# A change to a kernel

A Trainium2 kernel in raw Bass. Each change is traced through the code before it is run; then its result is given, and at the end why.

## The inputs

From the reference program:

~~~python
D_MODEL = 1024
BATCH = 1
SEQ = 1024
DEPTH = 1
A_HEADS = 4
A_QK_DIM = 64
A_WIDTH = A_HEADS * 2 * A_QK_DIM
Q_BLOCK = 128
N_BUCKETS = 32
MAX_DISTANCE = 128
B_HEADS = 4
B_HEAD_DIM = 64
B_WIDTH = B_HEADS * B_HEAD_DIM
B_DECAY_LORA = 64
B_AAA_LORA = 64
B_GATE_LORA = 128
B_LNX_EPS = 64e-5
C_GROUPS = 4
C_GROUP_DIM = 64
C_WIDTH = C_GROUPS * C_GROUP_DIM
CHUNK = 128
A_COLS = 3 * A_WIDTH
B_COLS = 3 * B_WIDTH + B_DECAY_LORA + B_AAA_LORA + B_GATE_LORA
C_COLS = 2 * C_WIDTH
IN_COLS = A_COLS + B_COLS + C_COLS
MIX_WIDTH = A_WIDTH + B_WIDTH + C_WIDTH
N_EXPERTS = 64
TOP_K = 8
N_GROUPS = 8
TOPK_GROUPS = 4
EXPERTS_PER_GROUP = N_EXPERTS // N_GROUPS
D_EXPERT = 256
D_SHARED = 256
ROUTED_SCALE = 2.5
EXPERT_BLOCK = 256
RMS_EPS = 1e-6
kernel_name = 'hybrid_diffattn_rwkv7_gmlp_moe_block'
~~~

The reference program's inputs, by name, type and shape:

~~~text
x: float32 [1, 1024, 1024]
c: float32 [1, 1024]
w_ada: float32 [1, 1024, 6144]
b_ada: float32 [1, 6144]
norm_pre_mix: float32 [1, 1024]
norm_post_mix: float32 [1, 1024]
norm_pre_ffn: float32 [1, 1024]
norm_post_ffn: float32 [1, 1024]
w_in: float32 [1, 1024, 3072]
w_out: float32 [1, 1024, 1024]
rel_bias_table: float32 [32, 4]
diff_lambda: float32 [1, 4, 64]
diff_subln: float32 [1, 128]
rwkv_mu: float32 [1, 1024]
rwkv_w0: float32 [1, 256]
rwkv_w2: float32 [1, 64, 256]
rwkv_a0: float32 [1, 256]
rwkv_a2: float32 [1, 64, 256]
rwkv_g2: float32 [1, 128, 256]
rwkv_k_k: float32 [1, 256]
rwkv_k_a: float32 [1, 256]
rwkv_r_k: float32 [1, 4, 64]
rwkv_lnx_g: float32 [1, 256]
rwkv_lnx_b: float32 [1, 256]
gmlp_ln_g: float32 [1, 256]
gmlp_ln_b: float32 [1, 256]
gmlp_w_s: float32 [1, 4, 128, 128]
gmlp_b_s: float32 [1, 4, 128]
router_w: float32 [1, 1024, 64]
router_bias: float32 [1, 64]
exp_w1: float32 [1, 64, 1024, 256]
exp_w3: float32 [1, 64, 1024, 256]
exp_w2: float32 [1, 64, 256, 1024]
shared_w1: float32 [1, 1024, 256]
shared_w3: float32 [1, 1024, 256]
shared_w2: float32 [1, 256, 1024]
~~~

## The kernel

This version passes the check below. Parts that the changes do not touch are left out, as marked.

~~~python
import concourse.bass as bass
from concourse import mybir
from contextlib import ExitStack
import math
import numpy as np
F32 = mybir.dt.float32
F32R = mybir.dt.float32r
ALU = mybir.AluOpType
ACT = mybir.ActivationFunctionType
AX = mybir.AxisListType
P = 128
D = 1024
# ... lines 13 to 18 left out
BH, BD = 4, 64
BW = BH * BD
CG, CD = 4, 64
CW = CG * CD
A_COLS, B_COLS = 3 * AW, 3 * BW + 64 + 64 + 128
# ... lines 24 to 33 left out
        self.eng, self.sem, self.n = eng, sem, 0
    def then(self, ins):
        self.n += 1
        ins.then_inc(self.sem, 1)
        self.eng.wait_ge(self.sem, self.n)
# ... lines 39 to 42 left out
def project(nc, io, dr, keep):
# ... lines 44 to 47 left out
    HALF = 2 * D
    GELU_AT = lambda t: 5 + 4 * t
    ADA_AT = [u for u in range(5, 6 * UNITS) if u % 5 in (0, 2, 4)][:2 * KC]
    with ExitStack() as ctx:
        sb = lambda n, s, dt=F32: ctx.enter_context(nc.sbuf_tensor(n, s, dt))
        spent = keep["spent"]
        def sem(n):
            spent.append(ctx.enter_context(nc.semaphore(n)))
            return spent[-1]
        hT = [sb(f"hT_{n}", [P, KC, S], F32R) for n in ("high", "low")]
# ... lines 58 to 68 left out
        e_col, cond, one = sb("e_col", [P, KC]), sb("cond", [P, KC]), sb("one_col", [P, 1])
        scale, shift = sb("scale_col", [P, KC]), sb("shift_col", [P, KC])
        mod, modT = sb("mod_col", [P, 4 * KC]), sb("mod_rows", [4 * KC, P])
        xs, st = sb("x_stats", [P, 3, NT]), sb("z_stats", [P, 5])
        bank = [ctx.enter_context(nc.psum_tensor(f"pbank{n}", [P, BANK], F32)) for n in range(8)]
# ... lines 74 to 111 left out
        def _(sp):
# ... lines 113 to 116 left out
            for k in range(KC):
                sp.dma_start(ada_first[k], io["w_ada"][0][k * P:(k + 1) * P, 0:HALF]).then_inc(ada_in[k], 16)
# ... lines 119 to 136 left out
            def store_yc(t):
                sp.wait_ge(yc_ready, t + 1)
                sp.dma_start(dr["ymix"][t * P:(t + 1) * P, AW + BW:D], yc[:]).then_inc(yc_out, 16)
# ... lines 140 to 152 left out
            sp.dma_start(dr["rows"][0, HALF:].rearrange("(n p) -> n p", p=P), modT[:]).then_inc(rows_out, 16)
# ... lines 154 to 157 left out
            for h in range(AH):
                src = bass.AP(by_dist.tensor, h * P * 3 * P + P - 1, [[3 * P - 1, P], [1, 2 * P]])
                sp.dma_start(keep["bias"][:, h, :], src).then_inc(bias_in, 16)
# ... lines 161 to 166 left out
        def _(pool):
            pool.wait_ge(x_mm, KC)
            for n in range(2 * KC):
# ... lines 170 to 172 left out
                pool.dma_start(ada_slot[n % 2], io["w_ada"][0][r * P:(r + 1) * P, HALF * (1 + n // KC):HALF * (2 + n // KC)]).then_inc(slot_in[n % 2], 16)
        @block.scalar
        def _(act):
# ... lines 176 to 178 left out
            act.activation(e_col[:], e_col[:], ACT.Exp, scale=-1.0).then_inc(c_exp, 1)
# ... lines 180 to 182 left out
            for b in range(2):
# ... lines 184 to 188 left out
                act.activation(xs[:, 2, s], xs[:, 1, s], ACT.Exp, scale=-0.5).then_inc(x_rstd, 1)
                for k in range(KC):
# ... lines 191 to 194 left out
                    act.activation(hT[0][:, k, b * BANK:(b + 1) * BANK], at[:], ACT.Identity, scale=col, bias=add).then_inc(hT_high, 1)
                    if k % 2:
                        if b:
                            act.wait_ge(hT_low, k + 1)
                        act.activation(full[k // 2], at[:], ACT.Identity, scale=col, bias=add).then_inc(full_ready, 1)
# ... lines 200 to 224 left out
            for u in range(6 * UNITS):
# ... lines 226 to 232 left out
                if 0 <= t < NT and at == 0:
                    act.wait_ge(arg_ready, t + 1)
                    act.activation(zt[:], zt[:], ACT.Exp, scale=-1.0).then_inc(e_ready, 1)
                if 0 <= t < NT and at == 1:
# ... lines 237 to 239 left out
                    act.activation(st[:, 4:5], st[:, 3:4], ACT.Exp, scale=-0.5).then_inc(v_rstd, 1)
        @block.vector
        def _(dve):
            step = Steps(dve, dve_step)
            tt, ts, stt = dve.tensor_tensor, dve.tensor_scalar, dve.scalar_tensor_tensor
            dve.memset(one[:], 1.0).then_inc(ones_ready, 1)
# ... lines 246 to 267 left out
            stt(scale[:], scale[:], 1.0, cols[:, 48:56], ALU.add, ALU.mult).then_inc(mod_ready, 1)
            dve.wait_ge(mod_ready, 1)
            def low(g, i):
                dve.wait_ge(high_done, g * 4 + i + 1)
                tt(w_low[g % 2][:, pieces[i], :], w_raw[g % 2][:, pieces[i], :], w_high[g % 2][:, pieces[i], :], ALU.subtract).then_inc(low_done, 1)
            for b in range(2):
                dve.wait_ge(x_rstd, b + 1)
                for t in range(4 * b, 4 * b + 4):
                    ts(x[t], x[t], xs[:, 2, t:t + 1], None, ALU.mult).then_inc(xn_ready, 1)
                for k in range(KC):
# ... lines 278 to 285 left out
                    tt(hT[1][:, k, s], whole, hT[0][:, k, s], ALU.subtract).then_inc(hT_low, 1)
# ... lines 287 to 291 left out
            tt(w_sT[:], ps_m[:].rearrange("p (g n) -> p g n", g=CG), upper[:].unsqueeze(1).to_broadcast([P, CG, P]), ALU.mult).then_inc(wsT_done, 1)
            def gelu_arg(t):
# ... lines 294 to 297 left out
                ts(zt[:], zt[:], -80.0, None, ALU.max).then_inc(arg_ready, 1)
            def gelu(t):
# ... lines 300 to 305 left out
                step.then(ts(st[:, 1:2], st[:, 0:1], -1.0 / CW, None, ALU.mult))
                ts(v, v, st[:, 1:2], None, ALU.add).then_inc(var_in, 1)
            def normed(t):
                v = z[:, t, CW:2 * CW]
                dve.wait_ge(v_rstd, t + 1)
                step.then(stt(v, v, st[:, 4:5], ln_g[:], ALU.mult, ALU.mult))
                tt(v, v, ln_b[:], ALU.add).then_inc(v_ready, 1)
            def gate(t):
# ... lines 314 to 316 left out
                for g in range(CG):
                    c = slice(g * CD, (g + 1) * CD)
                    q = stt(yc[:, c], ps_s[:, c], b_s[:, g:g + 1], z[:, t, c], ALU.add, ALU.mult)
                q.then_inc(yc_ready, 1)
            for u in range(6 * UNITS):
                g, n = u // UNITS, u % UNITS
                if n % 2 == 1 and g < 5:
                    low(g + 1, n // 2)
# ... lines 325 to 344 left out
            dve.tensor_copy(table_b[:], table[:].unsqueeze(2).to_broadcast([N_BUCKETS + 1, AH, P])).then_inc(table_done, 1)
            def bias_of(h):
                dve.wait_ge(bias_mm, h + 1)
                step.then(dve.tensor_copy(st[:, 0:1], ps_s[:, 0:1]))
                ts(bias_rows[:, h, :], ps_s[:, 0:3 * P], st[:, 0:1], None, ALU.subtract).then_inc(bias_rows_ready, 1)
# ... lines 350 to 354 left out
            step.then(stt(m(2), m(2), 1.0, cols[:, 64:72], ALU.add, ALU.mult))
# ... lines 356 to 362 left out
        def _(pe):
# ... lines 364 to 367 left out
            def column_sums(part, ps, at):
                pe.wait_ge(ada_sum, (part + 1) * KC)
                for n in range(2 * KC):
                    q = mm(ps[:, at + n:at + n + 1], acc[part % 2][:, n * P:(n + 1) * P], one[:], start=True, stop=True)
# ... lines 372 to 440 left out
def attend(nc, io, dr, keep):
    with ExitStack() as ctx:
# ... lines 443 to 445 left out
        def sem(n):
            spent.append(ctx.enter_context(nc.semaphore(n)))
            return spent[-1]
        ident, qT, kT, v, bias = keep["ident"], keep["qT"], keep["kT"], keep["v"], keep["bias"]
        zero = sb("zero_row", [1, B_COLS])
# ... lines 451 to 462 left out
        consts_in, zero_done, lam_dot, lam_exp, dve_step, act_step = (sem(n) for n in (
            "att_consts_in", "zero_done", "lam_dot", "lam_exp", "att_dve_step", "att_act_step"))
# ... lines 465 to 467 left out
        mixed, before = keep["mixed"], keep["pb_before"]
# ... lines 469 to 475 left out
        def _(pool):
# ... lines 477 to 480 left out
            for c in range(2):
                pool.wait_ge(pb_first[c], 32)
                step.then(tt(before[c][:], before[c][:], mixed[c][:], ALU.subtract))
                step.then(tt(before[c][:], before[c][:], keep["rwkv"]["mu"][:], ALU.mult))
                step.then(tt(mixed[c][:], mixed[c][:], before[c][:], ALU.add))
        @block.sync
        def _(sp):
            sp.dma_start(lp[:], io["diff_lambda"].rearrange("l a b -> l (a b)").partition_broadcast(P)).then_inc(consts_in, 16)
            sp.dma_start(gain[:], io["diff_subln"][0:1, :].partition_broadcast(P)).then_inc(consts_in, 16)
# ... lines 490 to 496 stand in the diff
            for i, (h, n) in enumerate(ITEMS):
                sp.wait_ge(o_ready, i + 1)
# ... lines 499 to 502 left out
        def _(act):
            load_exp_and_ln(nc, act)
            step = Steps(act, act_step)
            def exponentials(i):
# ... lines 507 to 510 left out
                for m in range(2):
                    q = act.activation(p[i % 2][m][:, 0:L], ps_s[i % 2][:, m, 0:L], ACT.Exp, bias=st[i % 4][:, m:m + 1],
# ... lines 513 to 520 left out
            def stats(i):
                s = st[i % 4]
                act.wait_ge(o_mm, i + 1)
                act.activation(s[:, 5:6], s[:, 2:3], ACT.Square, scale=math.sqrt(RMS_EPS))
                step.then(act.activation(junk[:], ps_o[:, 0:P], ACT.Square, accum_out=s[:, 8:9]))
                step.then(act.activation(s[:, 9:10], s[:, 8:9], ACT.Ln, scale=1.0 / P, bias=s[:, 5:6]))
                act.activation(s[:, 10:11], s[:, 9:10], ACT.Exp, scale=-0.5).then_inc(o_rstd, 1)
            for r in range(N + 3):
# ... lines 529 to 536 left out
                if r == 0:
                    act.wait_ge(lam_dot, 1)
                    act.activation(lam[:, 2:4], lam[:, 0:2], ACT.Exp).then_inc(lam_exp, 1)
        @block.vector
# ... lines 541 to 549 stand in the diff
                w = min(L, 2 * P)
                dve.wait_ge(s_mm, i + 1)
# ... lines 552 to 554 left out
                step.then(tt(near, near, bias[:, h, 2 * P - w:2 * P].unsqueeze(1).to_broadcast([P, 2, w]), ALU.add))
                dve.tensor_reduce(st[i % 4][:, 0:2], ps_s[i % 2][:, :, 0:L], AX.X, ALU.max, negate=True).then_inc(s_max, 1)
            def lambdas():
# ... lines 558 to 562 left out
                step.then(ts(gain[:], gain[:], 1.0 - LAMBDA_INIT, None, ALU.mult))
                dve.wait_ge(lam_exp, 1)
                step.then(tt(lam[:, 0:1], lam[:, 3:4], lam[:, 2:3], ALU.subtract))
                step.then(ts(lam[:, 0:1], lam[:, 0:1], -LAMBDA_INIT, None, ALU.add))
            def combine(i):
# ... lines 568 to 572 left out
                step.then(stt(s[:, 4:5], s[:, 2:3], lam[:, 0:1], s[:, 4:5], ALU.mult, ALU.mult))
                stt(a[:, 0:L], p[i % 2][1][:, 0:L], s[:, 4:5], p[i % 2][0][:, 0:L], ALU.mult, ALU.add).then_inc(a_ready, 1)
            def normed(i):
# ... lines 576 to 578 left out
                stt(o[i % 2][:], ps_o[:, 0:P], st[i % 4][:, 10:11], gain[:], ALU.mult, ALU.mult).then_inc(o_ready, 1)
# ... lines 580 to 589 left out
        def _(pe):
            def scores(i):
# ... lines 592 to 595 left out
                for a in range(0, L, BANK):
                    z = min(a + BANK, L)
                    for m in range(2):
                        d = slice(m * AQK, (m + 1) * AQK)
# ... lines 600 to 628 left out
class Chunk:
    def __init__(self, sb, j):
# ... lines 631 to 637 stand in the diff
        self.gm = f("grams", BH, 4, P)
        self.D, self.DT, self.off, self.inv = (f(n, BH, P) for n in ("diag", "diagT", "off", "inv_diagT"))
        self.rhs = f("rhs", 2, BW)
        self.Us, self.taT, self.Sc = f("U", BW), f("taT", 2, P), f("state_mid", 2, 2, BD)
        self.ys, self.yq, self.yo = f("y", BW), f("y_sq", BW), f("y_out", BW)
def rwkv_constants(nc, io, dr, keep, sp):
    pr = lambda n: io[n][0:1, :].partition_broadcast(P)
    k = keep["rwkv"]
    for dst, src in ((k["mu"][:], pr("rwkv_mu")), (k["wa0"][:, 0:BW], pr("rwkv_w0")), (k["wa0"][:, BW:], pr("rwkv_a0")),
# ... lines 647 to 653 stand in the diff
def rwkv(nc, io, dr, keep):
    HALF = math.exp(-0.5)
    with ExitStack() as ctx:
# ... lines 657 to 659 left out
        def sem(n):
            spent.append(ctx.enter_context(nc.semaphore(n)))
            return spent[-1]
        bank = [ctx.enter_context(nc.psum_tensor(f"bank{n}", [P, BANK], F32)) for n in range(8)]
        ident = keep["ident"]
        mu, wa0, k_k, k_a, r_k, lnx_g, lnx_b, wa2, g2, mask4, masks, cum_m, halves_m = (keep["rwkv"][n] for n in (
            "mu", "wa0", "k_k", "k_a", "r_k", "lnx_g", "lnx_b", "wa2", "g2", "mask4", "masks", "cum_m", "halves_m"))
        chunk = [Chunk(sb, j) for j in range(2)]
        mixed = keep["mixed"]
        assert nc.sbuf_base <= MIXED_AT
        sb("p_mixed", [P, (MIXED_AT - nc.sbuf_base) // 4 + 4 * B_COLS])
        gate = [sb(f"gate{j}", [P, BW]) for j in range(4)]
        stat = [sb(f"per_head{j}", [P, 8, BH]) for j in range(3)]
        fact = [sb(f"state_factors{j}", [P, 4]) for j in range(3)]
        pow2, pow4, pow8 = (sb(n, [P, 2, 2, 2, P]) for n in ("pow2", "pow4", "pow8"))
        St, one = sb("state", [P, 2, BD]), sb("one", [P, 1])
        pb_in, y_out = ([sem(f"{n}{j}") for j in range(2)] for n in ("pb_in", "y_out"))
# ... lines 677 to 684 stand in the diff
        ta_mm, taT_ready, Sc_ready, U_mm, U_ready, state_mm, state_ready, Y_mm, y_copy, y_var, y_rstd, y_ready = (sem(n) for n in (
            "ta_mm", "taT_ready", "Sc_ready", "U_mm", "U_ready", "state_mm", "state_ready", "Y_mm", "y_copy", "y_var", "y_rstd", "y_ready"))
        rk_ready, bonus, vb_ready = sem("rk_ready"), sem("bonus"), sem("vb_ready")
        h3 = lambda x: x.rearrange("p (h d) -> p h d", h=BH)
        hc = lambda h: slice(h * BD, (h + 1) * BD)
        half = lambda h: slice(64 * (h % 2), 64 * (h % 2) + 64)
        bc = lambda col: col.unsqueeze(2).to_broadcast([P, BH, BD])
        mb = lambda n, heads=BH: masks[:, n, :].unsqueeze(1).to_broadcast([P, heads, P])
        ib = ident[:].unsqueeze(1).to_broadcast([P, BH, P])
        parity = lambda x, e: x.rearrange("p (a e) n -> p e a n", e=2)[:, e]
        pair = lambda x: x.rearrange("p (a n) -> p a n", a=2)
        heads = lambda e: slice(2 * e, 2 * e + 2)
        rhs_half = lambda w, e: w.rhs[:, :, e * P:(e + 1) * P].rearrange("p x (h d) -> p h x d", h=2)
        sums = lambda e: adds(e)[:, 0:2 * P].rearrange("p (h n) -> p h n", h=2)
# ... lines 699 to 701 left out
        v_of = lambda c, h: mixed[c % 4][:, 2 * BW + h * BD:2 * BW + (h + 1) * BD]
# ... lines 703 to 705 left out
        here = lambda c: 0 <= c < NT
        assert nc.sbuf_base <= YMIX_AT
# ... lines 708 to 714 stand in the diff
                sp.dma_start(dr["ymix"][c * P:(c + 1) * P, AW:AW + BW], chunk[c % 2].yo[:]).then_inc(y_out[c % 2], 16)
            for c in range(2, NT):
# ... lines 717 to 736 left out
        def _(pool):
# ... lines 738 to 742 left out
            def mix(c):
                w = chunk[c % 2]
                pool.wait_ge(pb_in[c % 2], c // 2 * 32)
                step.then(tt(w.prev[:], w.prev[:], w.cur[:], ALU.subtract))
# ... lines 747 to 751 left out
            def bonus_product(c):
                w = chunk[c % 2]
                pool.wait_ge(operands, c + 1)
                step.then(tt(w.rk[:], mixed[c % 4][:, 0:BW], w.k2[:], ALU.mult))
                tt(w.rk[:], w.rk[:], r_k[:], ALU.mult).then_inc(rk_ready, 1)
            def bonus_value(c):
                w = chunk[c % 2]
# ... lines 759 to 765 stand in the diff
                if here(c + 3):
                    mix(c + 3)
# ... lines 768 to 770 left out
        @block.scalar
        def _(act):
# ... lines 773 to 781 stand in the diff
                    act.wait_ge(inv_mm, at_mm(c, k, e))
                    if k in (2, 6):
# ... lines 784 to 792 left out
            def decay(c):
                w = chunk[c % 2]
                act.wait_ge(cum_mm, c + 1)
                act.wait_ge(cx_ready, c + 1)
                act.activation(w.dec[:, 0, :], bank[4][:, 0:BW], ACT.Exp)
                act.activation(w.dec[:, 1, :], bank[4][:, 0:BW], ACT.Exp, scale=-1.0)
                act.activation(w.dec[:, 2, :], w.cx[:], ACT.Exp)
                act.activation(fact[c % 3][:], bank[5][:, 0:4], ACT.Exp).then_inc(decays, 1)
            def kk_norm(c):
                s = stat[c % 3]
                act.wait_ge(kk_ss, c + 1)
                step.then(act.activation(s[:, 1, :], s[:, 0, :], ACT.Ln))
                act.activation(s[:, 2, :], s[:, 1, :], ACT.Exp, scale=-0.5).then_inc(kk_rstd, 1)
# ... lines 806 to 810 left out
            def copy_y(c):
# ... lines 812 to 814 left out
                act.copy(chunk[c % 2].ys[:], bank[7][:, 0:BW]).then_inc(y_copy, 1)
            def y_norm(c):
                s = stat[c % 3]
                act.wait_ge(y_var, c + 1)
                step.then(act.activation(s[:, 6, :], s[:, 5, :], ACT.Ln, scale=1.0 / BD, bias=keep["eps"][:, 2:3]))
# ... lines 820 to 826 stand in the diff
            def copy_gate(c):
                act.wait_ge(lora_mm, c + 1)
                if c >= 4:
                    act.wait_ge(y_ready, c - 3)
                act.copy(gate[c % 4][:], bank[7][:, 0:BW]).then_inc(g_ready, 1)
            def copy_X(c):
                act.wait_ge(X_mm, c + 1)
# ... lines 834 to 840 stand in the diff
                if here(c - 1):
                    copy_taT(c - 1)
# ... lines 843 to 873 left out
        def _(dve):
            step = Steps(dve, dve_step)
            tt, ts, stt = dve.tensor_tensor, dve.tensor_scalar, dve.scalar_tensor_tensor
            step.then(dve.memset(St[:], 0.0))
            step.then(dve.memset(one[:], 1.0))
# ... lines 879 to 887 left out
            def mix(c):
                w = chunk[c % 2]
                dve.wait_ge(pool_mix, c - 1)
                if c >= 4:
                    dve.wait_ge(Y_mm, c - 3)
                    dve.wait_ge(vb_ready, c - 3)
                tt(mixed[c % 4][:], w.prev[:], w.cur[:], ALU.add).then_inc(p_ready, 1)
            def lr_arguments(c):
                w, p = chunk[c % 2], mixed[c % 4]
                if c >= 2:
# ... lines 898 to 919 stand in the diff
                step.then(tt(w.tmp[:], w.kk[:], w.kk[:], ALU.mult))
                step.then(dve.tensor_reduce(s[:, 3, :], h3(w.tmp[:]), AX.X, ALU.add))
                ts(s[:, 0, :], s[:, 3, :], 1e-24, None, ALU.max).then_inc(kk_ss, 1)
# ... lines 923 to 929 stand in the diff
                    dve.wait_ge(rk_ready, c - 1)
                step.then(stt(w.k2[:], w.wa[:, BW:], -1.0, k_a[:], ALU.add, ALU.mult))
                step.then(stt(w.k2[:], w.k2[:], 1.0, p[:, BW:2 * BW], ALU.add, ALU.mult))
                dve.wait_ge(kk_rstd, c + 1)
                step.then(tt(h3(w.kk[:]), h3(w.kk[:]), bc(s[:, 2, :]), ALU.mult))
                step.then(tt(w.tmp[:], w.kk[:], w.wa[:, BW:], ALU.mult))
            def operand(c):
                w, p = chunk[c % 2], mixed[c % 4]
                dve.wait_ge(decays, c + 1)
# ... lines 939 to 942 left out
                stt(w.rhs[:, 0, :], w.kk[:], -1.0, w.dec[:, 2, :], ALU.mult, ALU.mult)
                tt(w.ops[:, 0, :], p[:, 0:BW], w.dec[:, 0, :], ALU.mult)
                tt(w.ops[:, 1, :], w.tmp[:], w.dec[:, 1, :], ALU.mult)
                tt(w.ops[:, 2, :], w.k2[:], w.dec[:, 1, :], ALU.mult).then_inc(operands, 1)
            def mask_grams(c, e):
# ... lines 948 to 951 left out
                for n in range(2):
                    q = tt(w.gm[:, 2 * e + n, :, :], bank[4 + n][:].rearrange("p (a n) -> p a n", a=4), mask4[:], ALU.mult)
                q.then_inc(masked, 1)
            def bonus_sum(c):
                dve.wait_ge(rk_ready, c + 1)
                dve.tensor_reduce(stat[c % 3][:, 4, :], h3(chunk[c % 2].rk[:]), AX.X, ALU.add).then_inc(bonus, 1)
# ... lines 958 to 969 left out
            def state_mid(c):
                f = fact[c % 3][:].rearrange("p (a b) -> p b a", b=2)[:, 0].unsqueeze(2).to_broadcast([P, 2, BD])
                Sc = chunk[c % 2].Sc
                dve.wait_ge(decays, c + 1)
# ... lines 974 to 980 left out
            def add_U(c):
                w = chunk[c % 2]
                dve.wait_ge(U_mm, c + 1)
                tt(w.Us[:], bank[6][:, 0:BW], w.rhs[:, 1, :], ALU.add).then_inc(U_ready, 1)
            def new_state(c):
                w = chunk[c % 2]
                f = fact[c % 3][:].rearrange("p (a b) -> p b a", b=2)[:, 1].unsqueeze(2).to_broadcast([P, 2, BD])
                dve.wait_ge(state_mm, c + 1)
                for e in range(2):
                    q = tt(St[half(e)], w.Sc[half(e), :, e, :], pair(bank[6][half(e), 2 * P:2 * P + 2 * BD]), ALU.add)
                step.then(q)
                tt(St[:], St[:], f, ALU.mult).then_inc(state_ready, 1)
            def y_centre(c):
# ... lines 994 to 1001 stand in the diff
                w, s = chunk[c % 2], stat[c % 3]
                dve.wait_ge(y_rstd, c + 1)
# ... lines 1004 to 1018 stand in the diff
                    kk_square(c + 1)
                if here(c - 2):
# ... lines 1021 to 1023 left out
                if here(c + 1):
                    cum_before(c + 1)
# ... lines 1026 to 1062 left out
        def _(pe):
            mm = pe.matmul
            pe.wait_ge(ready, 1)
            def inverse(c, k):
                w = chunk[c % 2]
                for e in range(2):
# ... lines 1069 to 1114 left out
                        else:
                            q = mm(s2, power(pow8, 0), rhs, start=True, stop=True)
# ... lines 1117 to 1128 stand in the diff
                pe.wait_ge(inv_add, at_add(c, 7, 1))
                if here(c + 1):
# ... lines 1131 to 1134 left out
            def U(c):
# ... lines 1136 to 1138 left out
                if here(c + 2):
                    pe.wait_ge(wa_ready, c + 3)
# ... lines 1141 to 1143 left out
            def state(c):
                w = chunk[c % 2]
                pe.wait_ge(U_ready, c + 1)
                for h in range(BH):
                    o = bank[6][half(h), 2 * P + (h // 2) * BD:2 * P + (h // 2 + 1) * BD]
# ... lines 1149 to 1160 left out
            def transpose_ops(c):
                w = chunk[c % 2]
                pe.wait_ge(operands, c + 1)
                for a in range(2):
                    for x in range(2):
                        o = slice((2 * a + x) * P, (2 * a + x + 1) * P)
# ... lines 1167 to 1188 left out
            def X(c):
# ... lines 1190 to 1194 left out
                for h in range(BH):
                    q = mm(bank[7][:, BW + h * BD:BW + (h + 1) * BD], w.gm[:, h, 2, :], v_of(c, h), start=True, stop=True)
                q.then_inc(X_mm, 1)
            def transpose_lr(c):
                w = chunk[c % 2]
                pe.wait_ge(lr_ready, c + 1)
                if here(c - 3):
                    pe.wait_ge(state_ready, c - 2)
                for n in range(2):
                    q = pe.transpose(bank[6][:, n * P:(n + 1) * P], w.lr[:, n * P:(n + 1) * P], ident[:])
                q.then_inc(lr_mm, 1)
            def lora(c):
                w = chunk[c % 2]
# ... lines 1208 to 1215 stand in the diff
                if here(c + 1):
                    cum(c + 1)
# ... lines 1218 to 1278 left out
def norm_route(nc, io, dr, keep):
    with ExitStack() as ctx:
        sb = lambda n, s, dt=F32: ctx.enter_context(nc.sbuf_tensor(n, s, dt))
        sem = lambda n: ctx.enter_context(nc.semaphore(n))
        cleared = keep["spent"]
        bank = [ctx.enter_context(nc.psum_tensor(f"rbank{n}", [P, BANK], F32)) for n in range(8)]
# ... lines 1285 to 1287 left out
        post, scale, shift = sb("post_scale", [P, D]), sb("scale2", [P, D]), sb("shift2", [P, D])
        e_bias = sb("router_bias", [P, E])
        ones, strict, before = sb("ones", [P, P]), sb("strict", [P, P]), sb("group_before", [P, NG, NG])
# ... lines 1291 to 1297 left out
        cnt, more, nblk, end, ind, nbc = sb("counts", [E, 1]), sb("more", [E, 8]), sb("n_blocks", [E, 1]), sb("end", [E, 1]), sb("ended", [E, NB]), sb("nbc", [E, P])
        row_f, row, list_rows = sb("list_row_f", [P, 1]), sb("list_row", [P, 1], mybir.dt.int32), sb("list_rows", [P, P])
        ps_a, ps_b, ps_c = lane[0].t0, lane[0].t1, lane[1].t0
        lists_out, lists_in, W_out = [sem(f"lists_out{j}") for j in range(2)], sem("lists_prefilled"), [sem(f"weights_out{j}") for j in range(2)]
        consts_in, weights_in, zero_done, zero_out, dve_step, act_step = (sem(n) for n in (
# ... lines 1303 to 1316 left out
        rows = lambda t: slice(t * P, (t + 1) * P)
# ... lines 1318 to 1320 left out
        def _(sp):
# ... lines 1322 to 1325 left out
            for dst, src in ((post[:], row_of(2)), (scale[:], row_of(4)), (shift[:], row_of(3)),
# ... lines 1327 to 1338 left out
            sp.wait_ge(zero_done, 1)
# ... lines 1340 to 1391 left out
        def _(act):
# ... lines 1393 to 1402 left out
            def y_norm(t):
# ... lines 1404 to 1409 left out
                act.activation(w.st[:, 4:5], w.st[:, 3:4], ACT.Exp, scale=-0.5).then_inc(rstd_done, 1)
            def x_norm(t):
# ... lines 1412 to 1415 left out
                act.activation(w.st[:, 7:8], w.st[:, 6:7], ACT.Exp, scale=-0.5).then_inc(rstd2_done, 1)
# ... lines 1417 to 1423 left out
            def shared_sig(t):
# ... lines 1425 to 1428 left out
                act.activation(w.sg[:], w.sg[:], ACT.Exp, scale=-1.0).then_inc(sig_done, 1)
            def score_exp(t):
                w = lane[t % 2]
                act.wait_ge(logit_done, t + 1)
                act.activation(w.sc[:], w.sc[:], ACT.Exp, scale=-1.0).then_inc(exp_done, 1)
# ... lines 1434 to 1460 left out
        def _(dve):
            step = Steps(dve, dve_step)
            tt, ts, stt = dve.tensor_tensor, dve.tensor_scalar, dve.scalar_tensor_tensor
            dve.memset(lane[0].ysh[:], 0.0).then_inc(zero_done, 1)
            step.then(dve.memset(seen[:], 0.0))
            def x_rows(t):
# ... lines 1467 to 1475 left out
                stt(w.x2[:, BANK:], w.p1[:], w.st[:, 4:5], post[:, BANK:], ALU.mult, ALU.mult).then_inc(xn_done, 1)
# ... lines 1477 to 1489 left out
            def shared_arg(t):
                w = lane[t % 2]
                dve.wait_ge(up_mm, t + 1)
                ts(w.sg[:], w.p1[:, 0:F], -80.0, None, ALU.max).then_inc(arg_done, 1)
# ... lines 1494 to 1506 left out
            def logits(t):
                w = lane[t % 2]
                dve.wait_ge(route_mm, t + 1)
                ts(w.sc[:], w.t1[:, 0:E], -80.0, None, ALU.max).then_inc(logit_done, 1)
            def select(t):
# ... lines 1512 to 1534 left out
                ts(w.sel[:], w.left[:], DROP, None, ALU.is_equal).then_inc(sel_done, 1)
# ... lines 1536 to 1543 left out
            def places(t):
# ... lines 1545 to 1552 left out
                ts(w.dest[:], w.top[:], -1.0, None, ALU.add).then_inc(pos_done, 1)
            def block_counts():
# ... lines 1555 to 1558 left out
                dve.tensor_copy(nbc[:], nblk[:].to_broadcast([E, P])).then_inc(sched_sums, 1)
            def block_ends():
                dve.wait_ge(sched_mm, 2)
                step.then(dve.tensor_copy(end[:], ps_b[0:E, 0:1]))
                ts(ind[:], iota_b[0:E, :], end[:], None, ALU.is_ge).then_inc(sched_ends, 1)
            def block_rows():
# ... lines 1565 to 1567 left out
                ts(row[:], row_f[:], float(E * LISTS), None, ALU.min).then_inc(row_ready, 1)
# ... lines 1569 to 1723 left out
def experts(nc, io, dr, keep):
    I32 = mybir.dt.int32
    DE = D + E
    with ExitStack() as ctx:
        sb = lambda n, s, dt=F32: ctx.enter_context(nc.sbuf_tensor(n, s, dt))
        sem = lambda n: ctx.enter_context(nc.semaphore(n))
# ... lines 1730 to 1734 left out
        w13_s = [[sb(f"w13_{n}{j}", [P, 2, KC, F], F32R) for n in ("high", "low")] for j in range(2)]
# ... lines 1736 to 1742 left out
        xT = [sb(f"xT_{n}", [P, KC, P], F32R) for n in ("high", "low")]
# ... lines 1744 to 1852 left out
        def _(dve):
# ... lines 1854 to 1857 left out
            def split_rest(n, par):
                w = entry(dve, 1, n, SLOTS - 1)
                for m, (which, k) in enumerate(PIECES):
                    dve.wait_ge(w_high, n * 4 + m + 1)
                    dve.tensor_tensor(w13_s[par][1][:, which, k], w13[:, bass.ds(w, 1), which, k].squeeze(1),
                                      w13_s[par][0][:, which, k], ALU.subtract).then_inc(w_low, 1)
            def x_rest(n, j):
                dve.wait_ge(x_copied, n + 1)
                dve.tensor_tensor(xT[1][:, 0:4, :], ps_x[0][:].rearrange("p (k n) -> p k n", k=4), xT[0][:, 0:4, :], ALU.subtract)
                dve.tensor_tensor(xT[1][:, 4:8, :], ps_x[1][:].rearrange("p (k n) -> p k n", k=4), xT[0][:, 4:8, :], ALU.subtract).then_inc(x_low, 1)
# ... lines 1868 to 1931 left out
def load_up(eng, io, keep, e, s):
    w13 = keep["w_experts"][:, s, 0:2 * KC * F].rearrange("p (a k f) -> p a k f", a=2, k=KC)
    for which, name in enumerate(("exp_w1", "exp_w3")):
        view = io[name][0].rearrange("e (p k) f -> e p k f", p=P)[bass.ds(e, 1)].squeeze(0)
        for half in range(2):
            k = slice(half * KC // 2, (half + 1) * KC // 2)
# ... lines 1938 to 1943 left out
def finish(nc, io, dr, keep, out):
    with ExitStack() as ctx:
        sb = lambda n, s: ctx.enter_context(nc.sbuf_tensor(n, s, F32))
        sem = lambda n: ctx.enter_context(nc.semaphore(n))
# ... lines 1948 to 1953 left out
        rstd, sums, outs = sem("f_rstd"), sem("f_sums"), sem("f_out")
# ... lines 1955 to 1964 left out
        def _(act):
            load_exp_and_ln(nc, act)
            step = Steps(act, act_step)
            for t in range(NT):
                act.wait_ge(acc_in[t], 16)
                step.then(act.activation(junk[t % 2][:], a[t][:], ACT.Square, accum_out=st[:, t, 0:1]))
                step.then(act.activation(st[:, t, 1:2], st[:, t, 0:1], ACT.Ln, scale=1.0 / D, bias=keep["eps"][:, 0:1]))
                act.activation(st[:, t, 2:3], st[:, t, 1:2], ACT.Exp, scale=-0.5).then_inc(rstd, 1)
# ... lines 1973 to 1981 left out
def t5_buckets(n):
    exact = N_BUCKETS // 2
    nf = np.maximum(n, 1).astype(np.float32)
    large = exact + (np.log(nf / exact) / math.log(MAX_DISTANCE / exact) * (N_BUCKETS - exact)).astype(np.int32)
    return np.where(n < exact, n, np.minimum(large, N_BUCKETS - 1))
def constants():
    s, t = np.arange(P)[:, None], np.arange(P)[None, :]
    f = lambda x: np.ascontiguousarray(x, dtype=np.float32)
    dist = 2 * P - 1 - np.arange(3 * P)
    onehot = np.zeros((N_BUCKETS + 1, 3 * P), np.float32)
    onehot[np.where(dist >= 0, t5_buckets(np.maximum(dist, 0)), N_BUCKETS), np.arange(3 * P)] = 1
    lower, upper = s > t, s < t
    block = s // 16 == t // 16
    masks = [lower, lower & block, upper & block, lower & ~block]
    mid = P // 2 - 1
    return {
        "c_ident": f(s == t),
        "c_upper": f(s <= t),
# ... lines 2000 to 2006 stand in the diff
        "c_thresholds": f(np.broadcast_to([-1] + [P * n for n in range(1, S // P)], (E, 8))),
        "c_iota_b": f(np.arange(NB)[None, :]),
        "c_slot_step": f(np.broadcast_to([[(e + 1) % SLOTS - e % SLOTS] for e in range(E)], (E, P))),
        "c_iota_p": f(np.arange(P)[None, :]),
        "c_ids": f(np.arange(NT)[None, :] * P + np.arange(P)[:, None]),
        "c_iota_c": f(np.arange(P)[:, None]),
# ... lines 2013 to 2019 stand in the diff
        sb = lambda n, s: ctx.enter_context(nc.sbuf_tensor(n, s, F32))
        keep = {"spent": [], "ident": sb("ident", [P, P]), "upper": sb("upper", [P, P]), "eps": sb("eps", [P, 4])}
        consts_in = ctx.enter_context(nc.semaphore("masks_in"))
# ... lines 2023 to 2035 left out
        with ExitStack() as qkv:
            for n, s in (("qT", [P, AH, S]), ("kT", [P, AH, S]), ("v", [P, NT, AW])):
                keep[n] = qkv.enter_context(nc.sbuf_tensor(n, s, F32))
            keep["bias"] = nc.alloc_sbuf_tensor_at("bias", [P, AH, 2 * P], F32, offset=BIAS_AT)
            project(nc, io, dr, keep)
# ... lines 2041 to 2047 stand in the diff
            keep["mixed"] = [nc.alloc_sbuf_tensor_at(f"p_mixed{j}", [P, B_COLS], F32, offset=MIXED_AT + j * B_COLS * 4) for j in range(4)]
            keep["pb_before"] = [nc.alloc_sbuf_tensor_at(f"pb_before{j}", [P, B_COLS], F32, offset=MIXED_AT - (j + 1) * B_COLS * 4) for j in range(2)]
# ... lines 2050 to 2062 left out
        rwkv(nc, io, dr, keep)
# ... lines 2064 to 2074 left out
_INS = ['x', 'c', 'w_ada', 'b_ada', 'norm_pre_mix', 'norm_post_mix', 'norm_pre_ffn', 'norm_post_ffn',
        'w_in', 'w_out', 'rel_bias_table', 'diff_lambda', 'diff_subln', 'rwkv_mu', 'rwkv_w0', 'rwkv_w2', 'rwkv_a0', 'rwkv_a2',
        'rwkv_g2', 'rwkv_k_k', 'rwkv_k_a', 'rwkv_r_k', 'rwkv_lnx_g', 'rwkv_lnx_b', 'gmlp_ln_g', 'gmlp_ln_b', 'gmlp_w_s', 'gmlp_b_s',
        'router_w', 'router_bias', 'exp_w1', 'exp_w3', 'exp_w2', 'shared_w1', 'shared_w3', 'shared_w2']
def kernel(**inputs):
# ... lines 2080 to 2082 left out
    arrays, io = {}, {}
    for name, a in [(n, np.ascontiguousarray(inputs[n])) for n in _INS] + list(constants().items()):
        arrays[f"in_{name}"] = a
        io[name] = nc.dram_tensor(f"in_{name}", a.shape, mybir.dt.from_np(a.dtype), kind="ExternalInput").ap()
# ... lines 2087 to 2100 left out
~~~

## The check

Each version is built for the chip and then run in the instruction-level simulator with its race detector on. The run must end, and the outputs must be finite and agree with the reference within bounds. A version can fail by a data race, a semaphore race, a deadlock, NaN or inf, wrong values, a read of memory that it has not written, or a refusal by the build. The simulator fills memory that was never written with NaN and refuses most reads of bytes that still belong to an earlier tile. The race detector takes semaphore waits and drains, with what follows from them, as order. Queue order serves between TensorE's matmuls and transposes, except in the row-tile case below; on another engine it does not order a compute instruction's write after an earlier compute instruction's read, whatever the distance. It also counts as data races, when nothing orders them, two engines on one PSUM bank and 32-partition quadrant, reads included; two matmuls from different row tiles of one tiling mode into one bank and quadrant; and two Pool instructions in which different Q7 cores both read or both write the same 16 partitions, the cores being counted from each operand's start partition. A wait on an engine's compute instruction covers its earlier compute instructions. Most reads of SBUF or PSUM bytes last written under another tensor's name are refused, padding included.

## Change 1, to the kernel above

~~~diff
--- before.py
+++ after.py
@@ -490,7 +490,7 @@
             rwkv_constants(nc, io, dr, keep, sp)
             sp.wait_ge(zero_done, 1)
             sp.dma_start(dr["pb"][0:1, :], zero[:]).then_inc(keep["rwkv_in"], 16)
-            sp.wait_ge(keep["rwkv_in"], 16 * 16)
+            sp.wait_ge(keep["rwkv_in"], 16 * 17)
             for c in range(2):
                 sp.dma_start(mixed[c][:], dr["pb"][c * P + 1:(c + 1) * P + 1, :]).then_inc(pb_first[c], 16)
                 sp.dma_start(before[c][:], dr["pb"][c * P:(c + 1) * P, :]).then_inc(pb_first[c], 16)
@@ -541,9 +541,7 @@
         def _(dve):
             step = Steps(dve, dve_step)
             tt, ts, stt = dve.tensor_tensor, dve.tensor_scalar, dve.scalar_tensor_tensor
-            dve.memset(zero[:], 0.0)
-            dve.memset(keep["rwkv"]["wa2"][0:64, BW:], 0.0)
-            dve.memset(keep["rwkv"]["wa2"][64:128, 0:BW], 0.0).then_inc(zero_done, 1)
+            dve.memset(zero[:], 0.0).then_inc(zero_done, 1)
             def row_max(i):
                 h, n = ITEMS[i]
                 L = (n + 1) * P
@@ -631,7 +629,7 @@
         f = lambda n, *s: sb(f"{n}{j}", [P, *s])
         self.cur, self.prev = f("pb_cur", B_COLS), f("pb_prev", B_COLS)
         self.lr, self.lrT = f("low_rank", 2 * P), f("low_rankT", 2 * P)
-        self.wa, self.lw, self.cx = f("w_a", 2 * BW), f("log_decay", BW), f("cum_before", BW)
+        self.wa, self.cx = f("w_a", 2 * BW), f("cum_before", BW)
         self.kk, self.k2, self.tmp, self.rk, self.vb = (f(n, BW) for n in ("kk", "k2", "tmp", "r_k2", "v_bonus"))
         self.dec, self.ops = f("decays", 3, BW), f("operands", 3, BW)
         self.arT, self.bkT = f("arT", 2, 2, P), f("bkT", 2, 2, P)
@@ -647,7 +645,8 @@
                      (k["k_k"][:], pr("rwkv_k_k")), (k["k_a"][:], pr("rwkv_k_a")),
                      (k["r_k"][:], io["rwkv_r_k"].rearrange("l a b -> l (a b)").partition_broadcast(P)),
                      (k["lnx_g"][:], pr("rwkv_lnx_g")), (k["lnx_b"][:], pr("rwkv_lnx_b")),
-                     (k["wa2"][0:64, 0:BW], io["rwkv_w2"][0]), (k["wa2"][64:128, BW:], io["rwkv_a2"][0]), (k["g2"][:], io["rwkv_g2"][0]),
+                     (k["wa2"][0:64], io["rwkv_w2"][0]), (k["wa2"][64:128], io["rwkv_a2"][0]),
+                     (k["g2"][64:128], io["rwkv_g2"][0][0:64]), (k["g2"][0:64], io["rwkv_g2"][0][64:128]),
                      (k["mask4"][:], io["c_mask4"]), (k["masks"][:], io["c_masks"]), (k["cum_m"][:], io["c_cum"]),
                      (k["halves_m"][:], io["c_halves"])):
         sp.dma_start(dst, src).then_inc(keep["rwkv_in"], 16)
@@ -677,8 +676,8 @@
         dve_step, act_step, pool_step, w_out_in, ready = (sem(n) for n in ("rwkv_dve_step", "rwkv_act_step", "rwkv_pool_step", "w_out_in", "rwkv_ready"))
         pool_mix, p_ready, lr_args, lr_sig, lr_ready, lr_mm, lrT_ready, lora_mm, g_ready = (sem(n) for n in (
             "pool_mix", "p_ready", "lr_args", "lr_sig", "lr_ready", "lr_mm", "lrT_ready", "lora_mm", "g_ready"))
-        wa_ready, wa_sig, lw_ready, cum_mm, cx_ready, kk_ss, kk_rstd, decays, operands = (sem(n) for n in (
-            "wa_ready", "wa_sig", "lw_ready", "cum_mm", "cx_ready", "kk_ss", "kk_rstd", "decays_ready", "operands_ready"))
+        wa_ready, wa_sig, cum_mm, cx_ready, kk_ss, kk_rstd, decays, operands = (sem(n) for n in (
+            "wa_ready", "wa_sig", "cum_mm", "cx_ready", "kk_ss", "kk_rstd", "decays_ready", "operands_ready"))
         ops_mm, opsT_ready, gram_mm, masked, A_mm, X_mm, X_ready, DT_ready, off_ready, inv_ready = (sem(n) for n in (
             "ops_mm", "opsT_ready", "gram_mm", "masked", "A_mm", "X_mm", "X_ready", "DT_ready", "off_ready", "inv_ready"))
         inv_mm, inv_copy, inv_add = sem("inv_mm"), sem("inv_copy"), sem("inv_add")
@@ -708,7 +707,7 @@
         block = ctx.enter_context(nc.Block())
         @block.sync
         def _(sp):
-            sp.wait_ge(keep["rwkv_in"], 16 * 16)
+            sp.wait_ge(keep["rwkv_in"], 16 * 17)
             sp.sem_inc(ready, 1)
             def store(c):
                 sp.wait_ge(y_ready, c + 1)
@@ -759,7 +758,8 @@
                 pool.wait_ge(bonus, c + 1)
                 if c >= 2:
                     pool.wait_ge(y_ready, c - 1)
-                tt(h3(w.vb[:]), h3(mixed[c % 4][:, 2 * BW:3 * BW]), bc(stat[c % 3][:, 4, :]), ALU.mult).then_inc(vb_ready, 1)
+                step.then(tt(h3(w.vb[:]), h3(mixed[c % 4][:, 2 * BW:3 * BW]), bc(stat[c % 3][:, 4, :]), ALU.mult))
+                tt(w.vb[:], w.vb[:], lnx_b[:], ALU.add).then_inc(vb_ready, 1)
             for c in range(-1, NT):
                 if here(c + 1):
                     bonus_product(c + 1)
@@ -773,9 +773,9 @@
             load_exp_and_ln(nc, act)
             step = Steps(act, act_step)
             def sigmoid(x, done):
-                step.then(act.activation(x[:], x[:], ACT.Exp, scale=-1.0))
-                step.then(act.activation(x[:], x[:], ACT.Ln, bias=one[:]))
-                act.activation(x[:], x[:], ACT.Exp, scale=-1.0).then_inc(done, 1)
+                step.then(act.activation(x, x, ACT.Exp, scale=-1.0))
+                step.then(act.activation(x, x, ACT.Ln, bias=one[:]))
+                act.activation(x, x, ACT.Exp, scale=-1.0).then_inc(done, 1)
             def copy_pow(c, k):
                 dst = (pow2, pow4, pow8, None, pow2, pow4, pow8)[k]
                 for e in range(2):
@@ -820,7 +820,7 @@
                 act.activation(s[:, 7, :], s[:, 6, :], ACT.Exp, scale=-0.5).then_inc(y_rstd, 1)
             def lr_sigmoid(c):
                 act.wait_ge(lr_args, c + 1)
-                sigmoid(chunk[c % 2].lr, lr_sig)
+                sigmoid(chunk[c % 2].lr[:, 0:192], lr_sig)
             def copy_lrT(c):
                 act.wait_ge(lr_mm, c + 1)
                 act.copy(chunk[c % 2].lrT[:], bank[6][:, 0:2 * P]).then_inc(lrT_ready, 1)
@@ -834,7 +834,7 @@
                 act.copy(chunk[c % 2].rhs[:, 1, :], bank[7][:, BW:2 * BW]).then_inc(X_ready, 1)
             def wa_sigmoid(c):
                 act.wait_ge(wa_ready, c + 1)
-                sigmoid(chunk[c % 2].wa, wa_sig)
+                sigmoid(chunk[c % 2].wa[:], wa_sig)
             for c in range(-2, NT + 1):
                 if here(c):
                     copy_pow(c, 0)
@@ -898,22 +898,17 @@
                     dve.wait_ge(p_ready, c - 1)
                     dve.wait_ge(lr_mm, c - 1)
                 ts(w.lr[:, 0:64], p[:, 3 * BW:3 * BW + 64], 2.0, -80.0, ALU.mult, ALU.max)
-                ts(w.lr[:, 64:128], p[:, 3 * BW + 64:3 * BW + 128], 0.0, None, ALU.mult)
-                ts(w.lr[:, 128:256], p[:, 3 * BW + 128:], -80.0, None, ALU.max).then_inc(lr_args, 1)
+                dve.tensor_copy(w.lr[:, 192:256], p[:, 3 * BW + 64:3 * BW + 128])
+                ts(w.lr[:, 64:192], p[:, 3 * BW + 128:], -80.0, None, ALU.max).then_inc(lr_args, 1)
             def lr_values(c):
-                w, p = chunk[c % 2], mixed[c % 4]
+                w = chunk[c % 2]
                 dve.wait_ge(lr_sig, c + 1)
-                ts(w.lr[:, 0:64], w.lr[:, 0:64], 2.0, -1.0, ALU.mult, ALU.add)
-                dve.tensor_copy(w.lr[:, 64:128], p[:, 3 * BW + 64:3 * BW + 128]).then_inc(lr_ready, 1)
+                stt(w.lr[:, 0:64], w.lr[:, 0:64], 2.0, one[:].to_broadcast([P, 64]), ALU.mult, ALU.subtract).then_inc(lr_ready, 1)
             def wa_argument(c):
                 w = chunk[c % 2]
                 dve.wait_ge(lora_mm, c + 1)
                 step.then(tt(w.wa[:], bank[6][:], wa0[:], ALU.add))
                 ts(w.wa[:], w.wa[:], -80.0, None, ALU.max).then_inc(wa_ready, 1)
-            def log_decay(c):
-                w = chunk[c % 2]
-                dve.wait_ge(wa_sig, c + 1)
-                ts(w.lw[:], w.wa[:, 0:BW], -HALF, None, ALU.mult).then_inc(lw_ready, 1)
             def kk_square(c):
                 w, p, s = chunk[c % 2], mixed[c % 4], stat[c % 3]
                 step.then(tt(w.kk[:], p[:, BW:2 * BW], k_k[:], ALU.mult))
@@ -923,7 +918,7 @@
             def cum_before(c):
                 w = chunk[c % 2]
                 dve.wait_ge(cum_mm, c + 1)
-                tt(w.cx[:], bank[4][:, 0:BW], w.lw[:], ALU.subtract).then_inc(cx_ready, 1)
+                stt(w.cx[:], w.wa[:, 0:BW], HALF, bank[4][:, 0:BW], ALU.mult, ALU.add).then_inc(cx_ready, 1)
             def key(c):
                 w, p, s = chunk[c % 2], mixed[c % 4], stat[c % 3]
                 if c >= 2:
@@ -994,8 +989,7 @@
                 w, s = chunk[c % 2], stat[c % 3]
                 dve.wait_ge(y_copy, c + 1)
                 step.then(dve.tensor_reduce(s[:, 3, :], h3(w.ys[:]), AX.X, ALU.add))
-                step.then(ts(s[:, 3, :], s[:, 3, :], -1.0 / BD, None, ALU.mult))
-                step.then(tt(h3(w.ys[:]), h3(w.ys[:]), bc(s[:, 3, :]), ALU.add))
+                step.then(stt(h3(w.ys[:]), bc(s[:, 3, :]), -1.0 / BD, h3(w.ys[:]), ALU.mult, ALU.add))
                 step.then(tt(w.yq[:], w.ys[:], w.ys[:], ALU.mult))
                 dve.tensor_reduce(s[:, 5, :], h3(w.yq[:]), AX.X, ALU.add).then_inc(y_var, 1)
             def y_final(c):
@@ -1004,15 +998,12 @@
                 dve.wait_ge(vb_ready, c + 1)
                 step.then(tt(h3(w.ys[:]), h3(w.ys[:]), bc(s[:, 7, :]), ALU.mult))
                 step.then(tt(w.ys[:], w.ys[:], lnx_g[:], ALU.mult))
-                step.then(tt(w.ys[:], w.ys[:], lnx_b[:], ALU.add))
                 step.then(tt(w.ys[:], w.ys[:], w.vb[:], ALU.add))
                 dve.wait_ge(g_ready, c + 1)
                 if c >= 2:
                     dve.wait_ge(y_out[c % 2], c // 2 * 16)
                 tt(w.yo[:], w.ys[:], gate[c % 4][:], ALU.mult).then_inc(y_ready, 1)
             for c in range(-2, NT + 2):
-                if here(c + 1):
-                    log_decay(c + 1)
                 if here(c - 1):
                     state_mid(c - 1)
                 if here(c + 1):
@@ -1117,12 +1108,12 @@
                     q.then_inc(inv_mm, 1)
             def cum(c):
                 w = chunk[c % 2]
-                pe.wait_ge(lw_ready, c + 1)
+                pe.wait_ge(wa_sig, c + 1)
                 if c:
                     pe.wait_ge(off_ready, c)
-                mm(bank[4][:, 0:BW], cum_m[:], w.lw[:], start=True, stop=True)
+                mm(bank[4][:, 0:BW], cum_m[:], w.wa[:, 0:BW], start=True, stop=True)
                 for a in range(2):
-                    q = mm(bank[5][:, 2 * a:2 * a + 2], w.lw[:, a * P:(a + 1) * P], halves_m[:], start=True, stop=True)
+                    q = mm(bank[5][:, 2 * a:2 * a + 2], w.wa[:, a * P:(a + 1) * P], halves_m[:], start=True, stop=True)
                 q.then_inc(cum_mm, 1)
             def transpose_ta(c):
                 w = chunk[c % 2]
@@ -1208,8 +1199,11 @@
                 pe.wait_ge(lrT_ready, c + 1)
                 if here(c - 3):
                     pe.wait_ge(y_copy, c - 2)
-                mm(bank[6][:], w.lrT[:, 0:P], wa2[:], start=True, stop=True)
-                mm(bank[7][:, 0:BW], w.lrT[:, P:2 * P], g2[:], start=True, stop=True).then_inc(lora_mm, 1)
+                low, high = slice(0, 64), slice(64, 128)
+                mm(bank[6][:, 0:BW], w.lrT[low, 0:P], wa2[low], start=True, stop=True)
+                mm(bank[7][:, 0:BW], w.lrT[high, 0:P], g2[high], start=True, stop=False)
+                mm(bank[7][:, 0:BW], w.lrT[low, P:2 * P], g2[low], start=False, stop=True)
+                mm(bank[6][:, BW:2 * BW], w.lrT[high, P:2 * P], wa2[high], start=True, stop=True).then_inc(lora_mm, 1)
             for c in range(-2, NT + 1):
                 if here(c):
                     inverse(c, 0)
@@ -2000,7 +1994,7 @@
         "c_onehot": onehot,
         "c_mask4": f(np.stack([upper, s <= t, upper, s <= t], 1)),
         "c_masks": f(np.stack(masks, 1)),
-        "c_cum": f((s <= t).astype(int) - (s <= mid).astype(int)),
+        "c_cum": f(-math.exp(-0.5) * ((s <= t).astype(int) - (s <= mid).astype(int))),
         "c_ones": f(np.ones((P, P))),
         "c_strict": f(upper),
         "c_before": f(np.broadcast_to(np.tril(np.ones((NG, NG)), -1), (P, NG, NG))),
@@ -2013,7 +2007,7 @@
         "c_empty": f(S + np.arange(P)[:, None]),
         "c_lists": f(np.broadcast_to(S + np.arange(P)[None, :], (E * LISTS + 1, P))),
         "c_list_at": f(np.arange(E)[None, :] * S + 1),
-        "c_halves": f(np.concatenate([s <= mid, s > mid], 1)),
+        "c_halves": f(-math.exp(-0.5) * np.concatenate([s <= mid, s > mid], 1)),
     }
 def build(nc, io, out, dr):
     with ExitStack() as ctx:
@@ -2041,7 +2035,7 @@
             keep["rwkv_in"] = ctx.enter_context(nc.semaphore("rwkv_in"))
             at, keep["rwkv"] = RWKV_AT, {}
             for n, s in (("mu", [P, B_COLS]), ("wa0", [P, 2 * BW]), ("k_k", [P, BW]), ("k_a", [P, BW]), ("r_k", [P, BW]), ("lnx_g", [P, BW]),
-                         ("lnx_b", [P, BW]), ("wa2", [P, 2 * BW]), ("g2", [P, BW]), ("mask4", [P, 4, P]), ("masks", [P, 4, P]), ("cum_m", [P, P]),
+                         ("lnx_b", [P, BW]), ("wa2", [P, BW]), ("g2", [P, BW]), ("mask4", [P, 4, P]), ("masks", [P, 4, P]), ("cum_m", [P, P]),
                          ("halves_m", [P, 2])):
                 keep["rwkv"][n] = nc.alloc_sbuf_tensor_at(n, s, F32, offset=at)
                 at += 4 * math.prod(s[1:])
~~~

### Trace

1. The hunks in order, without judgement.
 - `attend` sync: the wait on `keep["rwkv_in"]` goes from 16*16 to 16*17.
 - `attend` vector: two memsets of `wa2` corners go; `zero_done` moves to the `zero` memset.
 - `Chunk`: `lw` goes.
 - `rwkv_constants`: `wa2` becomes [P, BW], with w2 on partitions 0-63 and a2 on 64-127; `g2` loads in two swapped halves.
 - `rwkv` semaphores: `lw_ready` goes; the sync wait becomes 16*17.
 - Pool: `bonus_value` adds `lnx_b` into `w.vb`.
 - Scalar: `sigmoid` takes an access pattern; `lr` is passed as columns 0:192.
 - Vector: `lr` columns are reordered; `lr_values` becomes one `stt`; `log_decay` goes; `cum_before` becomes an `stt` on `wa` and bank 4; `y_centre` fuses two ops; `y_final` drops `lnx_b`.
 - TensorE: `cum` waits on `wa_sig` and reads `wa`; `lora` becomes four K=64 matmuls into banks 6 and 7.
 - Constants: `c_cum` and `c_halves` are scaled by -exp(-0.5).
 - `build`: `wa2` shrinks to [P, BW].

2. Does the constant count match 17? The old list is mu, two for wa0, k_k, k_a, r_k, lnx_g, lnx_b, two for wa2, g2, mask4, masks, cum_m and halves_m: 15 DMAs. The `pb` zero row makes 16. Splitting `g2` makes 16 + 1 = 17, so the full value is 272. Both waits ask for 272. Closed by the count.

3. Is every byte of `wa2` and `g2` written before use? `wa2[0:64]` and `wa2[64:128]` cover [128, 256]. `g2[64:128]` takes source rows 0:64 and `g2[0:64]` takes rows 64:128. `sp.sem_inc(ready, 1)` follows the 272 wait, and PE has `pe.wait_ge(ready, 1)`. The zero corners were needed only for the old K=128 product. `zero_done` still covers the `zero` row. No gap.

4. Does the `lr` layout agree with the weights? Columns 0:64 hold the decay argument, 64:192 the gate's 128 columns, and 192:256 the a-part. Transposing by 128 gives `lrT[:, 0:P]` with decay on partitions 0-63 and gate 0:64 on 64-127. `lrT[:, P:2P]` has gate 64:128 on 0-63 and a on 64-127. With swapped `g2`, the four products pair correctly: `wa2[low]` is w2, `g2[high]` is gate rows 0:64, `g2[low]` is rows 64:128, and `wa2[high]` is a2. The arithmetic is right.

5. Is the a-part column copy ordered before the transpose? `lr[:, 192:256]` is written before the instruction that increments `lr_args`; a wait on an engine's compute instruction covers its earlier compute instructions. ACT touches 0:192 only, signals `lr_sig`, and DVE signals `lr_ready` after the tanh step, which PE awaits. For `c` = 2 the rewrite of the same buffer sits behind `dve.wait_ge(lr_mm, c - 1)`, that is 1. Ordered. The new `stt` gives 2*sigmoid - 1, with `one` as a broadcast [P, 64] tensor, set under `step.then`.

6. Does removing `log_decay` drop a needed wait? It held `dve.wait_ge(wa_sig, c + 1)`. PE's `cum` now waits for `wa_sig` at c + 1, and `cum_before` waits for `cum_mm` at c + 1, so DVE's read of `wa` there follows the sigmoid. Numerically, `cx` was cum - (-HALF*wa); it is now wa*HALF + bank 4, where bank 4 holds the scaled cumulative sum. Equal. For chunk 2, `wa_argument` rewrites `wa` after `lora_mm` reaches 3, and PE issued `cum(0)` long before `lora(2)`. The call to `key` lies in left-out lines, so its distance from this wait is not settled from print; nothing rests on it.

7. Are `y_centre` and Pool ordered? The mean sum is completed by `step.then` before the fused `stt`, which yields -sum/64 + y. In `bonus_value`, the product is a `step.then`, and the second op adds `lnx_b` elementwise with the same partitions before `vb_ready`. The final sum is unchanged: y*lnx_g + (bonus + lnx_b). Pool's own wait on the constants is in left-out lines; it reads `r_k` from the same group already.

8. Now `lora`, at `c` = 0. After `pe.wait_ge(lrT_ready, 1)` the queue holds:
 - M1: partitions 0-63 (row tile 0), bank 6, columns 0:256.
 - M2: partitions 64-127 (row tile 64), bank 7, columns 0:256, `start=True, stop=False`.
 - M3: partitions 0-63 (row tile 0), bank 7, columns 0:256, `start=False, stop=True`.
 - M4: partitions 64-127, bank 6, columns 256:512, `then_inc(lora_mm, 1)`.

 Each operand is 64 partitions deep with 128 output partitions, so all four share one tiling mode, 64 rows by 128 columns, and each output covers all four quadrants.

9. Does queue order make M2 and M3 safe? Queue order serves between TensorE's matmuls and transposes except when different row tiles of one tiling mode write one bank and quadrant. M2 occupies the half of the array at partitions 64-127 and M3 the half at partitions 0-63. The Trainium skill's PSUM page states that different row tiles cannot access one bank at the same time and that software must synchronise them; measured, such writes raise the collision error. Between M2 and M3 there is no `then_inc`, no `wait_ge` and no drain. M3 moreover accumulates onto what M2 writes. So bank 7, quadrants 0-3, columns 0:256 has two unordered writers.

10. Do M1 and M4 conflict too? Same bank 6, same four quadrants, row tiles 0 and 64, disjoint columns. Disjoint columns do not help, because the rule is by bank and quadrant. M2 and M3 lie between them but bring no semaphore. A second pair of the same kind.

11. Was this present before? The old code used `w.lrT[:, 0:P]` with `wa2[:]`, K=128, one row tile, and one matmul per bank. The structure is new, and it repeats for every chunk.

12. Forecast. Counts, layouts, scales and the moved waits hold up. The M2/M3 pair is unordered on every schedule, at the first `lora` call, before any output could be compared; M1/M4 follows it. The expected report is a race on PSUM bank 7 between the two halves of the gate product.

Verdict before the run: it fails with a data race (chance of passing: 5 in 100).

### Result

The version failed with a data race.

~~~text
PsumBankConflict: PSUM bank conflict (core 0): PE WRITE(bank7) and the earlier PE WRITE(bank7) both use PSUM bank 7, partitions 0-31, and nothing orders them: the earlier instruction is PE instruction #1694 and engine PE is only synchronized with PE instructions through #1692. PSUM collision: two Tensor Engine matmuls from different row tiles (stationary operands at SBUF partitions 64 and 0, tiling mode 64x128) write the same PSUM bank quadrant (partitions 0-127 and 0-127) without ordering. The PE array runs different row tiles of one tiling mode concurrently; on trn2 this is NRT error 1004 (PSUM_COLLISION) at 4 or more fp32 columns per matmul and silently wrong sums at 1-2 columns.
Prior Instruction I-5876 :  PE Matmult out=[dt.float32@bank7_set:[[512, 128], [1, 256]]] in=[dt.float32@g2_2486_set+16384:[[256, 64], [1, 256]], dt.float32@low_rankT0_set+16384:[[256, 64], [1, 128]]] start_tensor_calc=True stop_tensor_calc=False tile_size=(64, 128) tile_position=(64, 0) 
Current Instruction I-5877 :  PE Matmult out=[dt.float32@bank7_set:[[512, 128], [1, 256]]] in=[dt.float32@g2_2486_set:[[256, 64], [1, 256]], dt.float32@low_rankT0_set+128:[[256, 64], [1, 128]]] start_tensor_calc=False stop_tensor_calc=True tile_size=(64, 128) tile_position=(0, 0) 
~~~

## Trying a fix

Step 9 found this fault: the earlier instruction, #1694 (I-5876, row tile 64), and I-5877 (row tile 0) write bank 7, while PE is synchronized only through #1692. One completion wait between the second and third `lora` matmuls must order this pair and step 10's bank 6 pair.

~~~diff
--- before.py
+++ after.py
@@ -682,4 +682,5 @@
             "ops_mm", "opsT_ready", "gram_mm", "masked", "A_mm", "X_mm", "X_ready", "DT_ready", "off_ready", "inv_ready"))
         inv_mm, inv_copy, inv_add = sem("inv_mm"), sem("inv_copy"), sem("inv_add")
+        lora_step = sem("lora_step")
         ta_mm, taT_ready, Sc_ready, U_mm, U_ready, state_mm, state_ready, Y_mm, y_copy, y_var, y_rstd, y_ready = (sem(n) for n in (
             "ta_mm", "taT_ready", "Sc_ready", "U_mm", "U_ready", "state_mm", "state_ready", "Y_mm", "y_copy", "y_var", "y_rstd", "y_ready"))
@@ -1054,4 +1055,5 @@
         def _(pe):
             mm = pe.matmul
+            step = Steps(pe, lora_step)
             pe.wait_ge(ready, 1)
             def inverse(c, k):
@@ -1202,5 +1204,5 @@
                 low, high = slice(0, 64), slice(64, 128)
                 mm(bank[6][:, 0:BW], w.lrT[low, 0:P], wa2[low], start=True, stop=True)
-                mm(bank[7][:, 0:BW], w.lrT[high, 0:P], g2[high], start=True, stop=False)
+                step.then(mm(bank[7][:, 0:BW], w.lrT[high, 0:P], g2[high], start=True, stop=False))
                 mm(bank[7][:, 0:BW], w.lrT[low, P:2 * P], g2[low], start=False, stop=True)
                 mm(bank[6][:, BW:2 * BW], w.lrT[high, P:2 * P], wa2[high], start=True, stop=True).then_inc(lora_mm, 1)
~~~

The wait covers the second matmul and the first before it, so the third and fourth may write banks 7 and 6. The third and fourth use different banks. The new semaphore takes the place of the removed `lw_ready`, so the total equals the original. The remaining risk lies in left-out lines: another 64-row matmul into bank 6 or 7 close to `lora`, or an old count on `rwkv_in`. Later waits such as `wa_ready` likely order the neighbours, so a pass is expected. Chance of passing: 85 in 100.

The patched version passed the check.

The run confirms that one completion wait after the second matmul suffices in the simulator; the patched version was not run on a chip. It cures the fault: writers of bank 7 and of bank 6 are now ordered, and the four K=64 products stay. The bank 6 pair was not tested alone. The forecast's remark on neighbouring waits such as `wa_ready` is a guess at left-out lines.

## Why change 1 failed

The rule that decides the case is in the message and on the Trainium skill's PSUM page: matmuls from different row tiles of one tiling mode may not write one bank and quadrant together, and software must synchronise them. Queue order does not serve there. Before the change, each bank had one K=128 matmul in `lora`, so no second row tile existed. Both sources give error 1004 from 4 fp32 columns up, and these matmuls write 256, so a chip is at risk too.

The trace in hindsight. The forecast was right, and steps 8 and 9 decided it. One remark is false: step 6 says that nothing rests on the place of `key`, yet `key` reads `w.wa[:, BW:]` with no wait of its own on the sigmoid. With the wait in `log_decay` gone, that read must come after another wait that covers the sigmoid, such as the one in `cum_before`. The count of 17 DMAs in step 2, 272 in all, recounts correctly. The M1/M4 pair of step 10 breaks the same rule on the printed lines, but the message does not name it, and the patched version orders both pairs with one wait. Step 6 rested partly on left-out lines for `cum(0)` preceding `lora(2)` and for the place of `key`, and step 7 for Pool's wait on the constants. The pass of the patched version, which keeps those edits, shows no fault of theirs in the simulator.

To carry over. When a full K=128 matmul is split into K=64 pieces, check each piece's start partition: pieces at 0 and 64 are different row tiles, so two that write one PSUM bank and quadrant, accumulating or at disjoint columns, need a completion wait or a drain between them.
